# A change to a kernel

A Trainium2 kernel in Tile. Each change is traced through the code before it is run; then its result is given, and at the end why.

## The inputs

From the reference program:

~~~python
D_MODEL = 1024
BATCH = 1
SEQ = 4096
DEPTH = 1
DEC_BATCH = 1
DEC_SEQ = 32
PAST_LEN = 1024
CHUNK = 64
D_MIX = 2 * D_MODEL
SSD_WIDTH = D_MODEL
SSD_HEAD_DIM = 64
SSD_HEADS = SSD_WIDTH // SSD_HEAD_DIM
SSD_GROUPS = 2
SSD_STATE = 128
SSD_CONV_W = 4
SSD_CHUNK = CHUNK
CONV_DIM = SSD_WIDTH + 2 * SSD_GROUPS * SSD_STATE
GMLP_WIDTH = D_MIX - SSD_WIDTH
GMLP_GROUPS = 8
GMLP_GROUP_DIM = GMLP_WIDTH // GMLP_GROUPS
GMLP_CHUNK = 128
D_IN_PROJ = SSD_WIDTH + CONV_DIM + SSD_HEADS + 3 * GMLP_WIDTH
EPS = 1e-6
kernel_name = "hybrid_ssd_gmlp_stream_step"
_drawn_inputs = setup_inputs
def setup_inputs(seed: int = 0) -> dict:
    key = jax.random.key(seed)
    ks = jax.random.split(key, 24)
    f32 = jnp.float32
    nrm = lambda k, s: jax.random.normal(k, s, dtype=f32)
    dt0 = jnp.exp(jax.random.uniform(ks[10], (DEPTH, SSD_HEADS), dtype=f32,
                                     minval=np.log(1e-3), maxval=np.log(1e-1)))
    return {
        "x_prompt": nrm(ks[0], (BATCH, SEQ, D_MODEL)),
        "x_sample": nrm(ks[1], (DEC_BATCH, DEC_SEQ, D_MODEL)),
        "state_conv": nrm(ks[2], (DEPTH, DEC_BATCH, SSD_CONV_W - 1, CONV_DIM)),
        "state_ssm": 0.1 * nrm(ks[3], (DEPTH, DEC_BATCH, SSD_HEADS, SSD_HEAD_DIM, SSD_STATE)),
        "c_prompt": nrm(ks[4], (BATCH, D_MODEL)),
        "c_sample": nrm(ks[5], (DEC_BATCH, D_MODEL)),
        "w_ada": 0.3 * D_MODEL ** -0.5 * nrm(ks[6], (DEPTH, D_MODEL, 3 * D_MODEL)),
        "b_ada": 0.01 * nrm(ks[7], (DEPTH, 3 * D_MODEL)),
        "g_pre": 1.0 + 0.1 * nrm(ks[8], (DEPTH, D_MODEL)),
        "g_post": 1.0 + 0.1 * nrm(ks[9], (DEPTH, D_MODEL)),
        "w_in": D_MODEL ** -0.5 * nrm(ks[11], (DEPTH, D_MODEL, D_IN_PROJ)),
        "conv_w": SSD_CONV_W ** -0.5 * nrm(ks[12], (DEPTH, SSD_CONV_W, CONV_DIM)),
        "conv_b": 0.01 * nrm(ks[13], (DEPTH, CONV_DIM)),
        "dt_bias": dt0 + jnp.log(-jnp.expm1(-dt0)),
        "a_log": jnp.log(jax.random.uniform(ks[14], (DEPTH, SSD_HEADS), dtype=f32, minval=1.0, maxval=16.0)),
        "d_skip": 1.0 + 0.1 * nrm(ks[15], (DEPTH, SSD_HEADS)),
        "g_v": 1.0 + 0.1 * nrm(ks[16], (DEPTH, GMLP_WIDTH)),
        "beta_v": 0.01 * nrm(ks[17], (DEPTH, GMLP_WIDTH)),
        "w_s": GMLP_CHUNK ** -0.5 * nrm(ks[18], (DEPTH, GMLP_GROUPS, GMLP_CHUNK, GMLP_CHUNK)),
        "b_s": 1.0 + 0.1 * nrm(ks[19], (DEPTH, GMLP_GROUPS, GMLP_CHUNK)),
        "w_out": D_MIX ** -0.5 * nrm(ks[20], (DEPTH, D_MIX, D_MODEL)),
    }
def setup_inputs(seed=0):
    import zlib
    import numpy as np
    out = dict(_drawn_inputs(seed))
    spreads = {}
    factors = {'g_post': 3.05, 'conv_b': 2.952, 'd_skip': 8.0, 'beta_v': 5.798, 'b_s': 4.925}
    for name, (base, spread) in spreads.items():
        noise = np.random.default_rng([zlib.crc32(name.encode()), seed]).standard_normal(out[name].shape)
        drawn = base * np.exp(spread * noise) if base else spread * noise
        out[name] = __import__('jax').numpy.asarray(drawn.astype(out[name].dtype))
    for name, factor in factors.items():
        out[name] = (out[name] * factor).astype(out[name].dtype)
    return out
~~~

## The kernel

This version passes the check below. Parts that the changes do not touch are left out, as marked.

~~~python
import itertools
import math
from contextlib import ExitStack
import concourse.bass as bass
import concourse.tile as tile
from concourse import mybir
from concourse._compat import with_exitstack
from concourse.masks import make_identity
F32 = mybir.dt.float32
F16 = mybir.dt.float16
BF16 = mybir.dt.bfloat16
I32 = mybir.dt.int32
# ... lines 13 to 15 left out
P = 128
DM = 1024
KT = DM // P
HD = 64
NH = 16
EPS = 1e-6
B23 = float(2 ** 23)
V_SC = 1024.0
RSQRT_MAGIC = float(0x5F3759DF)
OFF_Z, OFF_X, OFF_B, OFF_C, OFF_DT = 0, 1024, 2048, 2304, 2560
OFF_U, OFF_V, OFF_G = 2576, 3600, 4624
R_SH, R_SC, R_GP, R_CW, R_CB, R_BV, R_GV, R_D = 0, 8, 16, 24, 72, 84, 92, 100
# ... lines 28 to 33 stand in the diff
class Work:
    pass
class Stream:
    def __init__(self, name, idx, x, y, T, Q):
        self.name, self.idx, self.x, self.y, self.T, self.Q = name, idx, x, y, T, Q
        self.nch = T // Q
        self.end = False
@with_exitstack
def hybrid_step_kernel(ctx: ExitStack, tc: tile.TileContext, io: dict, out: list):
# ... lines 43 to 50 left out
    T = 512
    NB = SEQ // T
    SB = min(3, NB - 1)
    TS = x_s.shape[0]
    prompt = Stream("p", 0, x_p, y_p[0], T, P)
    sample = Stream("s", 1, x_s, y_s[0], TS, TS)
    const = ctx.enter_context(tc.tile_pool(name="const", bufs=1))
    wk = ctx.enter_context(tc.tile_pool(name="wk", bufs=1))
    psp = ctx.enter_context(tc.tile_pool(name="psp", bufs=8, space=bass.MemoryType.PSUM))
    dram = ctx.enter_context(tc.tile_pool(name="dram", bufs=1, space=bass.MemoryType.DRAM))
    def psum(name="ps"):
        return psp.tile([P, 512], F32, tag="ps", name=name)
    def big(name):
        return wk.tile([P, DM], F32, tag="big", name=name, bufs=6)
    def wslot(shape, dt, name):
        return wk.tile(shape, dt, tag="w", name=name, bufs=4)
    def region(b, name):
        return wk.tile([P, 7, 2, 4, 256], F16, tag=f"R{b % 2}", name=name, bufs=1)
    def tmp2(st, name):
        return wk.tile([P, st.T], F32, tag="t2" + st.name, name=name, bufs=5 if st is prompt else 2)
    def small(shape, name, dt=F32, bufs=2):
        return wk.tile(shape, dt, tag="sm_" + name, name=name, bufs=bufs)
    pend = []
    clk = [0, 0]
    def later(lag, fn, *args):
        if lag == 0:
            fn(*args)
            return
        clk[1] += 1
        pend.append((clk[0] + lag, clk[1], fn, args))
    def tick():
        clk[0] += 1
        while True:
            due = sorted((p for p in pend if p[0] <= clk[0]), key=lambda p: p[:2])
            if not due:
                return
            pend.remove(due[0])
            due[0][2](*due[0][3])
# ... lines 89 to 91 left out
    def newton(dst, t, yi, a):
        nc.vector.tensor_single_scalar(yi, t.bitcast(I32), 1, op=ALU.logical_shift_right)
        nc.vector.tensor_scalar(yi, yi, -1.0, RSQRT_MAGIC, op0=ALU.mult, op1=ALU.add)
        y = yi.bitcast(F32)
        for it in range(3):
            nc.vector.tensor_mul(a, y, y)
            nc.vector.tensor_mul(a, a, t)
            nc.vector.tensor_scalar(a, a, -0.5, 1.5, op0=ALU.mult, op1=ALU.add)
            nc.vector.tensor_mul(dst if it == 2 else y, y, a)
# ... lines 101 to 113 left out
    ps = psum("ps_rows")
# ... lines 115 to 128 left out
    def phase_a(st, t0, u, lag_sq, lag, then):
        cs = (u, u + 2) if st is prompt else (0,)
        ssq = small([P, len(cs)], "ssq" + st.name)
        xt = [load_x(st, t0 + c * st.Q, st.Q, "xa") for c in cs]
        later(lag_sq, phase_a_squares, st, xt, ssq)
        later(lag, phase_a_norm, st, xt, ssq, then)
        return xt
# ... lines 136 to 139 left out
    def phase_a_norm(st, xt, ssq, then):
        Q, n, nm = st.Q, len(xt), st.name
        t = small([P, n], "nt" + nm)[0:Q]
        nc.vector.tensor_scalar(t, ssq[0:Q], 1.0 / DM, EPS, op0=ALU.mult, op1=ALU.add)
        rs = small([P, n], "nr" + nm)[0:Q]
        yi = small([P, n], "ny" + nm, I32)[0:Q]
        a = small([P, n], "na" + nm)[0:Q]
        newton(rs, t, yi, a)
        for c, x in enumerate(xt):
# ... lines 149 to 152 left out
        then(xt)
    def new_rows(st, b):
        if st is prompt:
            st.hN = region(b, "hTp")
# ... lines 157 to 163 stand in the diff
        for k in range(2):
            for c in range(n):
                i = k * n + c
                nc.tensor.transpose(ps[:, i * Q:(i + 1) * Q], xt[c][0:Q, (q + 4 * k) * P:(q + 4 * k + 1) * P],
                                    ident[0:Q, 0:Q])
        return ps
    def phase_a_split(st, ps, u, q, alt=False):
        hN, n = st.hN, 2 * P if st is prompt else st.T
        t = tmp2(prompt, "ta")
        for k in range(2):
            g, s = [x[:, st.idx, q + 4 * k:q + 4 * k + 1] for x in (gcol, scol)]
            if alt:
                nc.vector.tensor_scalar(t[:, k * n:(k + 1) * n], ps[:, k * n:(k + 1) * n], g, s, op0=ALU.mult, op1=ALU.add)
            else:
                nc.scalar.activation(t[:, k * n:(k + 1) * n], ps[:, k * n:(k + 1) * n], AF.Identity, scale=g, bias=s)
        tt = nc.vector.tensor_tensor
        if st is sample:
            tt(t[:, 2 * n:3 * n], t[:, n:2 * n], t[:, 0:n], op=ALU.subtract)
            parts = [(t[:, 0:3 * n].rearrange("p (i t) -> p i t", i=3), slice(0, 3), slice(0, n))]
        else:
            d = tmp2(prompt, "tb")
            b11, b12, b21, b22 = [t[:, i * P:(i + 1) * P] for i in range(4)]
            t2, t3, n4 = [d[:, i * P:(i + 1) * P] for i in range(3)]
            tt(t3, b22, b12, op=ALU.subtract)
            tt(t2, t3, b11, op=ALU.add)
            tt(b12, b12, b11, op=ALU.subtract)
            tt(n4, b21, t2, op=ALU.subtract)
            cs = slice(u * P, (u + 1) * P)
            parts = [(t.rearrange("p (i t) -> p i t", i=4), slice(0, 4), cs),
                     (d[:, 0:3 * P].rearrange("p (i t) -> p i t", i=3), slice(4, 7), cs)]
        for i, (src, slots, cs) in enumerate(parts):
            split(hN[:, slots, 0, q, cs], hN[:, slots, 1, q, cs], src, nc.vector if alt and i else nc.gpsimd)
    def split(hi, lo, src, eng):
        nc.scalar.activation(hi, src, AF.Copy)
        eng.tensor_tensor(lo, src, hi, op=ALU.subtract)
# ... lines 199 to 213 left out
        ps = psum("ps_ssq")
# ... lines 215 to 257 left out
    def wtile(k, s, first):
# ... lines 259 to 265 left out
        for pi in range(2):
            w0, w1 = w.f[2 * pi:2 * pi + 2]
            src = operand(s, w0[:, 0:512], w0[:, 512:1024], w1[:, 0:512], w1[:, 512:1024],
# ... lines 269 to 307 left out
    def v_tile(s, h, first):
# ... lines 309 to 320 left out
        if s == 1 and not vtmp:
            vtmp.extend(wk.tile([P, 512], F32, tag=tag, name="vtmp", bufs=n) for tag, n in (("xdtp", 1), ("xsTp", 3), ("xsTp", 3), ("xsTp", 3)))
        for qq in range(2):
            q = 2 * h + qq
            src = operand(s, vw[0][q], vw[0][q + 4], vw[1][q], vw[1][q + 4],
# ... lines 326 to 329 left out
    def o_tile(half, k2, first):
        def parts(wt):
            wf = wslot([P, 2, 512], F32, "wf")
            nc.sync.dma_start(out=wf, in_=w_out_v[:, 2 * k2:2 * k2 + 2, half * 512:half * 512 + 512])
            return [(wt[:, :, 0], wt[:, :, 1], wf)]
        return mtile(o_dram, half * 8 + k2, parts, oscale.s, first)
    order, ready = [], []
    G0 = 4
    def plan():
        def out(first, n):
            for k in range(n):
                if first and 0 <= k - G0 < KT:
                    order.append((load_wa, (2, k - G0)))
                order.append((o_tile, (k // 8, k % 8, first)))
        for b in range(NB):
            first = b == 0
# ... lines 346 to 352 stand in the diff
        while order and len(ready) < n:
            fn, args = order.pop(0)
            ready.append(fn(*args))
# ... lines 356 to 358 left out
    def mod_rows(part, kts, pg, wget):
        for kt in kts:
            wa = wget(kt)
            for half in range(2):
                nc.tensor.matmul(pg[half][0:2], sc_c[:, kt, :], wa[half],
                                 start=(kt == 0), stop=(kt == KT - 1))
    def load_wa(part, kt):
        wa = wslot([P, DM], F32, "wa")
        nc.sync.dma_start(out=wa, in_=w_ada[kt * P:(kt + 1) * P, part * DM:(part + 1) * DM])
# ... lines 368 to 370 left out
        for half in range(2):
# ... lines 372 to 412 left out
        ps = psum("ps_rows")
# ... lines 414 to 426 left out
        for half in range(2):
# ... lines 428 to 436 left out
    for half in range(2):
        vw.append([wk.tile([P, 512], F32, tag="mixp", name="vw", bufs=16) for _ in range(KT)])
# ... lines 439 to 445 left out
    ps = psum("ps_modT")
    for part in range(2):
        for ct in range(KT):
            c0 = part * 2 * KT + ct * 2
            nc.tensor.transpose(ps[:, c0:c0 + 2], mrow[part][0:2, ct * P:(ct + 1) * P], ident[0:2, 0:2])
    for part, dst, row in ((0, scol, R_SH), (1, gcol, R_SC)):
# ... lines 452 to 458 left out
    nc.vector.tensor_scalar(bnd, gcol, math.sqrt(DM), None, op0=ALU.mult)
    nc.vector.tensor_single_scalar(bnd.bitcast(I32), bnd.bitcast(I32), 0x7FFFFFFF, op=ALU.bitwise_and)
    nc.vector.tensor_single_scalar(bnd2.bitcast(I32), scol.bitcast(I32), 0x7FFFFFFF, op=ALU.bitwise_and)
# ... lines 462 to 464 left out
    ps = psum("ps_bmx")
# ... lines 466 to 469 left out
    ps = psum("ps_bm1")
# ... lines 471 to 486 left out
    sp = {}
    def sp_load(g):
        sp[g] = small([P, 2 * P], "sp")
        nc.sync.dma_start(out=sp[g], in_=sp_dram[:, g, :])
    def begin(st, kind, i):
        w, Ts = Work(), st.T
# ... lines 493 to 501 left out
        w.xp = ([wk.tile([P, Ts + 3], F32, tag="L" + st.name, name="xp", bufs=4) for _ in range(2)] if kind == "b" else
                [wk.tile([P, Ts + 3], F32, tag="xp" + st.name, name="xp", bufs=2)])
        w.ct = (8 + i, 10 + i) if kind == "b" else (i,)
        for xp, ct in zip(w.xp, w.ct):
            nc.scalar.activation(xp[:, 0:3], st.halo[:, :, ct], AF.Copy)
        w.d = [xp[:, 3:Ts + 3] for xp in w.xp]
        if kind == "p":
            w.d.append(wk.tile([P, Ts], F32, tag="zs" + st.name, name="zs", bufs=nzs))
# ... lines 510 to 534 left out
        if sample in active:
            ps_f = psum("ps_few")
            pv = ps_f[:, 0:8 * TS].rearrange("p (c a t) -> p c a t", c=4, a=2)
        for s, (name, starts, slot) in enumerate(STEPS):
# ... lines 539 to 562 left out
        if sample in active:
# ... lines 564 to 574 left out
    def conv(st, xp, ct, dst):
        Ts = st.T
# ... lines 577 to 594 left out
    def dt_stage(st):
        Q, n = st.Q, st.nch
        nm = st.name
        ps = psum("ps_dt")
# ... lines 599 to 607 left out
        tmp = tmp2(prompt, "dtt")[0:Q, 0:5 * n * NH].rearrange("q (i c h) -> q i c h", i=5, h=NH)
# ... lines 609 to 611 left out
        nc.vector.tensor_tensor(t, t, dtb[0:Q].unsqueeze(1).to_broadcast([Q, n, NH]), op=ALU.add)
# ... lines 613 to 621 left out
        nc.vector.scalar_tensor_tensor(p, p, 1.0, z, op0=ALU.add, op1=ALU.mult)
        nc.vector.tensor_scalar_max(t, t, 0.0)
# ... lines 624 to 630 stand in the diff
            return small([P, n, NH], name + nm, dt, bufs)[0:Q]
        ps = psum("ps_ac")
# ... lines 633 to 635 left out
        st.ac = t3("ac")
        nc.vector.tensor_copy(st.ac.rearrange("q c h -> q (c h)"), ps[0:Q, 0:n * NH])
        st.dc = small([P, n, NH], "dc" + nm, bufs=1)
        nc.scalar.activation(st.dc.rearrange("q c h -> q (c h)"), ps[:, 256:256 + n * NH], AF.Exp)
        st.de = t3("de")
        nc.vector.tensor_tensor(st.de, ps[0:Q, 256:256 + n * NH].rearrange("q (c h) -> q c h", h=NH),
                                st.ac, op=ALU.subtract)
        nc.scalar.activation(st.de, st.de, AF.Exp)
        later(5, dt_rows, st)
    def dt_rows(st):
        Q, n, nm = st.Q, st.nch, st.name
        ps = psum("ps_a3")
# ... lines 648 to 651 left out
        st.acd = dram.tile([NH, st.T], F32, tag="acd" + nm, name="acd" + nm, bufs=2)
# ... lines 653 to 659 left out
    def c_stage(st, g, w):
        cT = wk.tile([P, st.T], F32, tag="cT" + st.name, name="cT", bufs=2)
# ... lines 662 to 664 left out
    def bc_stage(st, g):
        Q, n, Ts, nm = st.Q, st.nch, st.T, st.name
        bT, cT = st.bT[g], st.cT[g]
        ps = psum("ps_bt")
        for c in range(n):
            nc.tensor.transpose(ps[0:Q, c * P:(c + 1) * P], bT[:, c * Q:(c + 1) * Q], ident)
        bt = wk.tile([P, n, P], F32, tag="bt" + nm, name="bt", bufs=2)
        nc.scalar.activation(bt[0:Q].rearrange("q c m -> q (c m)"), ps[0:Q, 0:n * P], AF.Copy)
        st.bt.append(bt)
        ps = psum("ps_cb")
        for c in range(n):
            sl = slice(c * Q, (c + 1) * Q)
            nc.tensor.matmul(ps[0:Q, sl], bT[:, sl], cT[:, sl], start=True, stop=True)
        cb = wk.tile([P, n, Q], F32, tag="cb" + nm, name="cb", bufs=2)
        nc.vector.tensor_tensor(cb[0:Q], ps[0:Q, 0:Ts].rearrange("q (c l) -> q c l", l=Q),
                                tri[0:Q, 0:Q].unsqueeze(1).to_broadcast([Q, n, Q]), op=ALU.mult)
        st.cb.append(cb)
    NCH = T // P
    def by_rows(ps, x, w, first, last):
        steps = [(kk, a, b) for kk in range(2) for a, b in ((0, 0), (0, 1), (1, 0))]
# ... lines 685 to 687 left out
            seq = [(c, 3 * kk + n) for kk in range(2) for ns in ((0, 1), (2,)) for c in range(NCH) for n in ns]
        for i, (c, n) in enumerate(seq):
# ... lines 690 to 695 stand in the diff
            cs = slice(ct * P, (ct + 1) * P)
            nc.tensor.matmul(pv[:, :, ct], w[:, 0, cs], x, start=(first and ct == 0), stop=False)
            nc.tensor.matmul(pv[:, 0, ct], w[:, 1, cs], x[:, 0, :], start=False, stop=(last and ct == 3))
    def by_token(ps, hi, lo):
        t = tmp2(prompt, "byt")[:, 0:4 * TS]
        nc.scalar.activation(t, lo, AF.Copy)
# ... lines 702 to 715 stand in the diff
                    acc[i, name] = psum("ps_v")
                ps, n = acc[i, name], 0
                for q in range(4):
                    for a, b in PARTS:
                        nc.tensor.matmul(ps, prompt.h[:, slot, a, q, i * P:(i + 1) * P], wt[q // 2][:, q % 2, b, :],
# ... lines 721 to 723 left out
                tick()
                tick()
            if sample in active and s in FEW:
                j, op = FEW[s]
                for q in range(4):
# ... lines 729 to 735 stand in the diff
            for j in range(2):
                ps = psum("ps_v")
                by_token(ps, ps_t[:, 4 * j * TS:4 * (j + 1) * TS], ps_t[:, (8 + 4 * j) * TS:(12 + 4 * j) * TS])
# ... lines 739 to 779 stand in the diff
        last = len(st.mix) == 15
        if not st.mix:
            st.acc = wk.tile([P, st.T], F32, tag="acc" + st.name, name="acc", bufs=1)
            nc.scalar.activation(st.acc, m, AF.Square)
        else:
            sq = tmp2(st, "sq")
            nc.scalar.activation(sq, m, AF.Square)
            if last:
                st.accb = tmp2(st, "accb").bitcast(BF16)[:, 0:st.T]
            eng = nc.vector if last and st.end else nc.gpsimd
            eng.tensor_tensor(st.accb if last else st.acc, st.acc, sq, op=ALU.add)
        st.mix[k] = m
# ... lines 792 to 813 stand in the diff
            L = w.L[hh] = w.L[hh][0:Q]
            for c in range(st.nch):
                nc.scalar.activation(L[:, c, :], L[:, c, :], AF.Relu, scale=-1.0, bias=st.ac[:, c, 2 * j + hh:2 * j + hh + 1])
        later(1, pair_exp, st, j, w)
    def pair_exp(st, j, w):
# ... lines 819 to 872 stand in the diff
                nc.tensor.matmul(ps_y[hh * HD:(hh + 1) * HD, c * Q:(c + 1) * Q],
# ... lines 874 to 887 stand in the diff
        if st is sample:
            mx = st.mx[g]
            nc.gpsimd.tensor_tensor(mx, m, mx, op=ALU.mult)
            later(3, add_mix, st, 8 + g, mx)
# ... lines 892 to 897 stand in the diff
        Q, n, Ts = st.Q, st.nch, st.T
        ps = psum("ps_sp")
        d0 = g % 4 * P
        wsT = sp[g][:, 0:P].bitcast(F16).rearrange("p (a t) -> p a t", a=2)
        for c in range(n):
# ... lines 903 to 908 stand in the diff
                                       sp[g][:, P:P + Q].unsqueeze(1).to_broadcast([P, n, Q]),
                                       op0=ALU.mult, op1=ALU.add)
    def sample_spatial(g):
        sp_load(g)
        sample.mx.append(new_mix(sample))
        spatial(sample, g, sample.mx[g])
    def finalize_mix(st):
        Ts, nm, Q, n = st.T, st.name, st.Q, st.nch
        ps = psum("ps_ms")
        nc.tensor.matmul(ps[:, 0:Ts], onesb, st.accb, start=True, stop=True)
        sb = tmp2(st, "sb")
        nc.vector.tensor_scalar_max(sb, ps[:, 0:Ts], 2.0 ** -60)
        sbi = sb.bitcast(I32)
# ... lines 922 to 924 left out
        st.msplit = []
        for i in range(16):
            later(i // 2 * 4, mix_split, st, i, st.mix[i], sb)
    def mix_split(st, i, m, sb):
# ... lines 929 to 937 stand in the diff
        st.c2 = small([P, n], "c2" + nm)[0:Q]
        t = tmp2(st, "cd")[0:Q].rearrange("q (c t) -> q c t", c=n)
        nc.vector.tensor_tensor(t, sb[0:Q].rearrange("q (c t) -> q c t", c=n),
                                ident[0:Q, 0:Q].unsqueeze(1).to_broadcast([Q, n, Q]), op=ALU.mult)
        nc.vector.tensor_reduce(st.c2, t, axis=AX.X, op=ALU.add)
        nc.vector.tensor_scalar(st.c2, st.c2, oscale.s[0:Q], None, op0=ALU.mult)
        nc.vector.tensor_mul(st.c2, st.c2, st.c2)
        nc.vector.tensor_scalar(st.c2, st.c2, EPS, None, op0=ALU.mult)
    def out_rows_last(st, c, ps):
        Q = st.Q
        t, r, a = [small([P, 1], nm)[0:Q] for nm in ("ntp", "nrp", "nap")]
        yi = small([P, 1], "nyp", I32)[0:Q]
        nc.vector.tensor_tensor(t, st.os[0:Q, c, 0:1], st.os[0:Q, c, 1:2], op=ALU.add)
        nc.vector.scalar_tensor_tensor(t, t, 1.0 / DM, st.c2[:, c:c + 1], op0=ALU.mult, op1=ALU.add)
        newton(r, t, yi, a)
# ... lines 953 to 968 stand in the diff
            w = region(i, "wl").rearrange("p i a k t -> p (i a k t)")[:, 0:8192]
            w = w.rearrange("p (j k a c) -> p j k a c", j=4, k=2, a=2)
            for k in range(4):
                nc.sync.dma_start(out=w[:, k].rearrange("p a k c -> p (a k c)"), in_=o_dram[8 + 4 * i + k])
                wt.append(w[:, k])
        st.gp = gate_row(st)
        yield
        for c in range(st.nch):
            ps = psum("ps_out")
            for k2 in range(8):
                for kk in range(2):
                    for i, (a, b) in enumerate(((0, 0), (0, 1), (1, 0))):
# ... lines 981 to 985 left out
    def out_proj(active, first, final=False):
        for st in active:
            st.os = small([P, st.nch, 2], "os" + st.name)
        ps = {}
        if final:
# ... lines 991 to 996 stand in the diff
                ps_t = psum("ps_outT")
            for k2 in range(8):
                if first and 0 <= half * 8 + k2 - G0 < KT:
                    gate_step(half * 8 + k2 - G0)
                wt = wget()
                by_rows(ps[prompt], prompt.msplit[2 * k2:2 * k2 + 2], wt, k2 == 0, k2 == 7)
                if sample in active:
                    for kk in range(2):
                        kt = 2 * k2 + kk
                        by_column(ps_t, wt[:, kk], sample.msplit[kt], kt == 0, kt == 15)
                if k2 < 7:
                    yield
            if sample in active:
                by_token(ps[sample][0], ps_t[:, 0:4 * TS], ps_t[:, 4 * TS:8 * TS])
            for st in active:
                if half == 0:
                    st.o = [big("o") for _ in range(st.nch)]
                for c in range(st.nch):
                    osl = st.o[c][0:st.Q, half * 512:half * 512 + 512]
                    nc.scalar.activation(osl, ps[st][c][0:st.Q], AF.Square,
                                         accum_out=st.os[0:st.Q, c, half:half + 1])
                    nc.scalar.activation(osl, ps[st][c][0:st.Q], AF.Copy)
            if half == 0:
                yield
        if final:
            yield from rest
# ... lines 1023 to 1029 stand in the diff
            a = small([P, n], "na" + nm)[0:Q]
            nc.vector.tensor_tensor(t, st.os[0:Q, :, 0], st.os[0:Q, :, 1], op=ALU.add)
# ... lines 1032 to 1040 stand in the diff
        nc.vector.tensor_copy(hk, st.halo.rearrange("p k c -> p (k c)"))
        ps = psum("ps_f")
        nc.tensor.transpose(ps[0:36, 0:P], hk, ident)
        hr = tmp2(prompt, "hr")[0:36, 0:P]
        nc.vector.tensor_copy(hr, ps[0:36, 0:P])
        nc.sync.dma_start(out=conv_out.rearrange("k (c p) -> (k c) p", p=P), in_=hr)
        if st is sample:
            return
        so = big("so")
        for hb in range(2):
            ps = psum("ps_f")
            for i in range(4):
                j = hb * 4 + i
                nc.tensor.transpose(ps[:, i * P:(i + 1) * P], st.H[:, j * P:(j + 1) * P], ident)
# ... lines 1055 to 1057 left out
    prompt.H = const.tile([P, DM], F32, name="Hp")
    nc.gpsimd.memset(prompt.H, 0.0)
    prompt.halo = const.tile([P, 3, 12], F32, name="halo_p")
    nc.gpsimd.memset(prompt.halo, 0.0)
    gp_dram = dram.tile([2, DM], F32, name="gp_dram")
# ... lines 1063 to 1087 left out
        for half in range(2):
# ... lines 1089 to 1102 left out
    def spatial_products():
        r_sp.extend(wk.tile([P, 4, P], F32, tag=tag, name="r_sp", bufs=1) for tag in ("xdep", "hcp"))
# ... lines 1105 to 1127 left out
    def start_sample(lag):
        st = sample
        def then(xt):
# ... lines 1131 to 1134 left out
        st.halo = const.tile([P, 3, 12], F32, name="halo_s")
# ... lines 1136 to 1139 left out
        ps = psum("ps_h")
# ... lines 1141 to 1146 left out
    def sample_state_out(j, H):
        ps = psum("ps_f")
# ... lines 1149 to 1152 left out
    def v_output():
        gv, bv = wslot([P, DM], F32, "gv"), wslot([P, DM], F32, "bv")
        nc.sync.dma_start(out=gv[0:TS], in_=io["g_v"].to_broadcast([TS, DM]))
        nc.sync.dma_start(out=bv[0:TS], in_=io["beta_v"].to_broadcast([TS, DM]))
        nc.vector.tensor_mul(gv[0:TS], gv[0:TS], sample.vn[0:TS])
        nc.vector.tensor_tensor(gv[0:TS], gv[0:TS], bv[0:TS], op=ALU.add)
        nc.gpsimd.dma_start(out=v_s_out[0, 0], in_=gv[0:TS])
    nc.vector.tensor_scalar(sc_dt, sc_dt, a_inv, None, op0=ALU.mult)
    prev = None
    if SB == 0:
        start_sample(0)
    def start_rows(b, u, lag):
        def then(xt):
# ... lines 1166 to 1173 stand in the diff
        prompt.end = b == NB - 1
        prompt.h = prompt.hN
        if b == SB:
            sample.h = sample.hN
            active.append(sample)
        if first:
            for half in range(2):
                for k in range(KT):
                    later(k // 4 + 2 * half, vscale[half].squares, k, vw[half][k])
# ... lines 1183 to 1186 left out
            later(112, oscale.total)
        if first:
# ... lines 1189 to 1212 stand in the diff
        if b + 1 == SB:
            later(20, start_sample, 12)
        for k in range(1, NSS):
            if first and k + 1 < NSS:
# ... lines 1217 to 1220 left out
            if first and b + 1 < NB and k == 8:
                for u in range(2):
                    later(6 + 13 * u, start_rows, b + 1, u, 1)
            super_step(k, active)
        if first:
            drain()
        if b == SB:
            finish(sample, conv_s[0, 0])
        prev = active
    drain()
    finish(prompt, conv_p[0, 0])
    for st in prev:
# ... lines 1233 to 1240 stand in the diff
    seq, dec = shapes["x_prompt"][1], shapes["x_sample"][1]
    return [(1, seq, DM), (1, dec, DM), (1, 1, 3, 1536), (1, 1, NH, HD, P), (1, 1, 3, 1536),
            (1, 1, NH, HD, P), (1, 1, dec, DM)]
def kernel(**inputs):
# ... lines 1245 to 1254 left out
    for i, shape in enumerate(shapes):
        outs.append(nc.dram_tensor(f"out_{i}_dram", shape, F32, kind="ExternalOutput").ap())
# ... lines 1257 to 1260 left out
~~~

## The check

Each version is built for the chip and then run in the instruction-level simulator with its race detector on. The run must end, and the outputs must be finite and agree with the reference within bounds. A version can fail by a data race, a semaphore race, a deadlock, NaN or inf, wrong values, a read of memory that it has not written, or a refusal by the build. The simulator fills memory that was never written with NaN and refuses most reads of bytes that still belong to an earlier tile. Tile gives a tile its slot at its first write; tiles of one tag take their slots in the order in which the code first writes them, while other ready work may be reordered; a deadlock over slots is found when the kernel is built.

## Change 1, to the kernel above

~~~diff
--- before.py
+++ after.py
@@ -28,6 +28,8 @@
 B11, T1, B21, B22, T2, T3, N4 = range(7)
 STEPS = [("A", True, B11), ("B", True, T1), ("A", False, T2), ("C", True, B21), ("A", False, T3),
          ("B", False, B22), ("A", False, N4)]
+STEPS_V = [("A", True, B11, 0), ("C", True, B21, 3), ("A", False, T2, 2), ("B", True, T1, 1), ("A", False, T3, 4),
+           ("B", False, B22, 5), ("A", False, N4, 6)]
 HALF = {"A": ("A", 0), "B": ("B", 0), "C": ("B", 1)}
 LEAVES = [(0, 0, False), (1, 1, False), (0, 1, False), (0, 0, True), (1, 1, True), (0, 1, True), (1, 0, False)]
 PARTS = ((0, 0), (0, 1), (1, 0))
@@ -157,7 +159,7 @@
         else:
             st.hN = wk.tile([P, 3, 2, 4, st.T], F16, tag="hTs", name="hTs", bufs=1)
     def phase_a_kt(st, xt, u, q):
-        phase_a_split(st, phase_a_transpose(st, xt, q), u, q)
+        later(1, phase_a_split, st, phase_a_transpose(st, xt, q), u, q)
     def phase_a_transpose(st, xt, q):
         Q, n = st.Q, len(xt)
         ps = psum("ps_xT")
@@ -346,7 +348,7 @@
             order.extend((wtile, (0, s, first)) for s in range(7))
             if b > 0:
                 out(b == 1, 16)
-            order.extend((v_tile, (s, h, first)) for s in range(7) for h in range(2))
+            order.extend((v_tile, (s if first else STEPS_V[s][3], h, first)) for s in range(7) for h in range(2))
             order.extend((wtile, (k, s, first)) for k in range(1, NSS) for s in range(7))
         out(NB == 1, 16 if NB - 1 == SB else 8)
     def wfetch(n):
@@ -624,7 +626,7 @@
         st.dt = t3("dt")
         nc.vector.scalar_tensor_tensor(st.dt, p, 2.0, t, op0=ALU.mult, op1=ALU.add)
         nc.vector.tensor_tensor(e, st.dt, a_bc[0:Q].unsqueeze(1).to_broadcast([Q, n, NH]), op=ALU.mult)
-        later(8, dt_cumsum, st, e)
+        later(16, dt_cumsum, st, e)
     def dt_cumsum(st, e):
         Q, n, nm = st.Q, st.nch, st.name
         def t3(name, dt=F32, bufs=1):
@@ -690,6 +692,8 @@
             kk, a, b = steps[n]
             nc.tensor.matmul(ps[c], x[kk][:, a, c * P:(c + 1) * P], w[:, kk, b, :],
                              start=(first and n == 0), stop=(last and n == 5))
+            if i % 6 == 5:
+                tick()
     def by_column(ps, w, x, first, last):
         pv = ps[:, 0:8 * TS].rearrange("p (a c t) -> p a c t", a=2, c=4)
         for ct in range(4):
@@ -702,14 +706,15 @@
         nc.vector.tensor_tensor(t, t, hi, op=ALU.add)
         for ct in range(4):
             nc.tensor.transpose(ps[0:TS, ct * P:(ct + 1) * P], t[:, ct * TS:(ct + 1) * TS], ident)
-    def v_stage(active):
+    def v_stage(active, first):
         for st in active:
             st.v = [big("v") for _ in range(st.nch)]
         acc = {}
         if sample in active:
             ps_t = psum("ps_vT")
             pv = ps_t.rearrange("p (a c t) -> p a c t", a=2, c=8)
-        for s, (name, starts, slot) in enumerate(STEPS):
+        steps = [(*x, s) for s, x in enumerate(STEPS)] if first else STEPS_V
+        for n_s, (name, starts, slot, s) in enumerate(steps):
             wt = [wget() for _ in range(2)]
             for i in range(2):
                 if starts:
@@ -729,7 +734,7 @@
                     for ct in range(4):
                         w = wt[q // 2][:, q % 2, :, ct * P:(ct + 1) * P]
                         nc.tensor.matmul(pv[:, :, 4 * j + ct], w[:, 0], sample.h[:, op, :, q, :],
-                                         start=(s == 0 and q == 0 and ct == 0), stop=False)
+                                         start=(n_s == 0 and q == 0 and ct == 0), stop=False)
                         nc.tensor.matmul(pv[:, 0, 4 * j + ct], w[:, 1], sample.h[:, op, 0, q, :],
                                          start=False, stop=(s == 6 and q == 3 and ct == 3))
         if sample in active:
@@ -739,41 +744,49 @@
                 nc.scalar.activation(sample.v[0][0:TS, j * 512:j * 512 + 512], ps[0:TS], AF.Identity,
                                      scale=sc_v[0:TS, j:j + 1])
         for st in active:
-            Q, n = st.Q, st.nch
-            mv = small([P, n, 2], "mv" + st.name)
-            for c in range(n):
-                bn = small([P, 2, 6], "bn" + st.name)
-                for half in range(2):
-                    nc.vector.bn_stats(bn[0:Q, half, :], st.v[c][0:Q, half * 512:half * 512 + 512])
-                nc.vector.bn_aggr(mv[0:Q, c, :], bn[0:Q])
-            t = small([P, n], "nt" + st.name)[0:Q]
-            r = small([P, n], "nr" + st.name)[0:Q]
-            yi = small([P, n], "ny" + st.name, I32)[0:Q]
-            a = small([P, n], "na" + st.name)[0:Q]
-            nc.vector.tensor_scalar(t, mv[0:Q, :, 1], EPS, None, op0=ALU.add)
-            newton(r, t, yi, a)
-            if st is sample:
-                st.vn = wslot([P, DM], F32, "vn")
-                nc.vector.tensor_scalar(st.vn[0:Q], st.v[0][0:Q], mv[0:Q, 0, 0:1], r[:, 0:1],
-                                        op0=ALU.subtract, op1=ALU.mult)
-            nc.vector.tensor_scalar(r, r, V_SC, None, op0=ALU.mult)
-            st.vsplit = []
-            for c in range(n):
-                later(4 * c, v_split, st, c, mv, r)
-            if st is sample:
-                st.mx = []
-                for g in range(KT):
-                    later(3 + 2 * g, sample_spatial, g)
+            mv = small([P, st.nch, 2], "mv" + st.name)
+            for c in range(st.nch):
+                later(1 + 2 * c, v_moments, st, c, mv)
+            later(1 + 2 * st.nch, v_norm, st, mv)
+    def v_moments(st, c, mv):
+        Q = st.Q
+        bn = small([P, 2, 6], "bn" + st.name)
+        for half in range(2):
+            nc.vector.bn_stats(bn[0:Q, half, :], st.v[c][0:Q, half * 512:half * 512 + 512])
+        nc.vector.bn_aggr(mv[0:Q, c, :], bn[0:Q])
+    def v_norm(st, mv):
+        Q, n = st.Q, st.nch
+        t = small([P, n], "nt" + st.name)[0:Q]
+        r = small([P, n], "nr" + st.name)[0:Q]
+        yi = small([P, n], "ny" + st.name, I32)[0:Q]
+        a = small([P, n], "na" + st.name)[0:Q]
+        nc.vector.tensor_scalar(t, mv[0:Q, :, 1], EPS, None, op0=ALU.add)
+        newton(r, t, yi, a)
+        if st is sample:
+            st.vn = wslot([P, DM], F32, "vn")
+            nc.vector.tensor_scalar(st.vn[0:Q], st.v[0][0:Q], mv[0:Q, 0, 0:1], r[:, 0:1],
+                                    op0=ALU.subtract, op1=ALU.mult)
+            v_output()
+        nc.vector.tensor_scalar(r, r, V_SC, None, op0=ALU.mult)
+        st.vsplit = []
+        for c in range(n):
+            later(3 * c, v_split, st, c, mv, r)
+        if st is sample:
+            st.mx = []
+            for g in range(KT):
+                later(4 + 2 * g, sample_spatial, g)
     def v_split(st, c, mv, r):
         Q = st.Q
         sp = st.v[c].bitcast(F16).rearrange("p (h a d) -> p h a d", h=2, a=2)
         for half in range(2):
-            t = tmp2(prompt, "vt")[0:Q]
-            nc.vector.tensor_scalar(t, st.v[c][0:Q, half * 512:half * 512 + 512], mv[0:Q, c, 0:1],
-                                    r[:, c:c + 1], op0=ALU.subtract, op1=ALU.mult)
-            nc.scalar.activation(sp[0:Q, half, 0], t, AF.Copy)
-            nc.gpsimd.tensor_tensor(sp[0:Q, half, 1], t, sp[0:Q, half, 0], op=ALU.subtract)
+            later(half, v_split_half, st, c, half, sp, mv, r)
         st.vsplit.append(sp)
+    def v_split_half(st, c, half, sp, mv, r):
+        Q = st.Q
+        t = tmp2(prompt, "vt")[0:Q]
+        nc.vector.tensor_scalar(t, st.v[c][0:Q, half * 512:half * 512 + 512], mv[0:Q, c, 0:1],
+                                r[:, c:c + 1], op0=ALU.subtract, op1=ALU.mult)
+        later(1, split, sp[0:Q, half, 0], sp[0:Q, half, 1], t, nc.gpsimd)
     def new_mix(st):
         return wk.tile([P, st.T], F32, tag="mix" + st.name, name="mix", bufs=16)
     def add_mix(st, k, m):
@@ -792,22 +805,21 @@
     def pair_x(st, j, w):
         w.xsT = wk.tile([P, st.T], F32, tag="xsT" + st.name, name="xsT", bufs=3)
         conv(st, w.xp[0], j, w.xsT)
-        lag = 15 if j == 1 else 8
-        later(lag - 8, pair_rows, st, j, w)
-        later(lag - 2, pair_decay, st, j, w)
-        later(lag, pair_xt, st, j, w)
+        lag = 7 if j == 1 else 0
+        later(lag, pair_rows, st, j, w)
+        later(lag + 4, pair_decay, st, j, w)
+        later(lag + 5, pair_xt, st, j, w)
     def pair_rows(st, j, w):
         w.L = []
         w.E = tmp2(st, "E")
         if st is sample:
             w.so = sample_state_in(j)
         for hh in range(2):
+            row = st.acd[2 * j + hh:2 * j + hh + 1, :]
             L = wk.tile([P, st.nch, st.Q], F32, tag="L" + st.name, name="L", bufs=4)
-            nc.scalar.dma_start(out=L.rearrange("p c l -> p (c l)"),
-                              in_=st.acd[2 * j + hh:2 * j + hh + 1, :].to_broadcast([P, st.T]))
+            nc.sync.dma_start(out=L.rearrange("p c l -> p (c l)"), in_=row.to_broadcast([P, st.T]))
+            nc.sync.dma_start(out=w.E[hh * HD:(hh + 1) * HD], in_=row.to_broadcast([HD, st.T]))
             w.L.append(L)
-            nc.scalar.dma_start(out=w.E[hh * HD:(hh + 1) * HD],
-                                in_=st.acd[2 * j + hh:2 * j + hh + 1, :].to_broadcast([HD, st.T]))
     def pair_decay(st, j, w):
         Q = st.Q
         for hh in range(2):
@@ -819,54 +831,58 @@
         for hh in range(2):
             nc.scalar.activation(w.L[hh], w.L[hh], AF.Exp, scale=-1.0)
         nc.scalar.activation(w.E, w.E, AF.Exp)
-        later(1, pair_mask, st, j, w)
-    def pair_mask(st, j, w):
-        for L in w.L:
-            nc.gpsimd.tensor_tensor(L, L, st.cb[j // 4][0:st.Q], op=ALU.mult)
+        for hh in range(2):
+            later(2 + hh, pair_mask, st, j, w, hh)
+    def pair_mask(st, j, w, hh):
+        nc.gpsimd.tensor_tensor(w.L[hh], w.L[hh], st.cb[j // 4][0:st.Q], op=ALU.mult)
     def pair_xt(st, j, w):
-        Q, n, Ts, nm = st.Q, st.nch, st.T, st.name
-        g = j // 4
+        Q, n = st.Q, st.nch
         ps = psum("ps_xt")
         for c in range(n):
             nc.tensor.transpose(ps[0:Q, c * P:(c + 1) * P], w.xsT[:, c * Q:(c + 1) * Q], ident)
+        later(1, pair_xdt, st, j, w, ps)
+        later(4, pair_state, st, j, w)
+    def pair_xdt(st, j, w, ps):
+        Q, n, nm = st.Q, st.nch, st.name
         w.xdt = wk.tile([P, n, P], F32, tag="xdt" + nm, name="xdt", bufs=1)[0:Q]
-        w.xde = wk.tile([P, n, P], F32, tag="xde" + nm, name="xde", bufs=1)[0:Q]
-        hs = slice(2 * j, 2 * j + 2)
-        for dst, src, f, eng in ((w.xdt, ps[0:Q, 0:n * P].rearrange("q (c m) -> q c m", c=n), st.dt, nc.vector),
-                                 (w.xde, w.xdt, st.de, nc.gpsimd)):
-            eng.tensor_tensor(dst.rearrange("q c (h p) -> q c h p", h=2),
-                              src.rearrange("q c (h p) -> q c h p", h=2),
-                              f[:, :, hs].unsqueeze(3).to_broadcast([Q, n, 2, HD]), op=ALU.mult)
-        later(4, pair_state, st, j, w)
+        pair_times(st, j, nc.vector, w.xdt, ps[0:Q, 0:n * P].rearrange("q (c m) -> q c m", c=n), st.dt)
+        later(1, pair_xde, st, j, w)
+    def pair_xde(st, j, w):
+        w.xde = wk.tile([P, st.nch, P], F32, tag="xde" + st.name, name="xde", bufs=1)[0:st.Q]
+        pair_times(st, j, nc.gpsimd, w.xde, w.xdt, st.de)
+    def pair_times(st, j, eng, dst, src, f):
+        eng.tensor_tensor(dst.rearrange("q c (h p) -> q c h p", h=2), src.rearrange("q c (h p) -> q c h p", h=2),
+                          f[:, :, 2 * j:2 * j + 2].unsqueeze(3).to_broadcast([st.Q, st.nch, 2, HD]), op=ALU.mult)
     def pair_state(st, j, w):
         n, nm = st.nch, st.name
-        g = j // 4
         ps_s = psum("ps_s")
         for c in range(n):
-            nc.tensor.matmul(ps_s[:, c * P:(c + 1) * P], st.bt[g][0:st.Q, c, :], w.xde[:, c, :],
+            nc.tensor.matmul(ps_s[:, c * P:(c + 1) * P], st.bt[j // 4][0:st.Q, c, :], w.xde[:, c, :],
                              start=True, stop=True)
         w.hc = wk.tile([P, n, P], F32, tag="hc" + nm, name="hc", bufs=1)
         if st is sample:
-            H = tmp2(prompt, "Hs")[:, 0:P]
+            w.H = tmp2(prompt, "Hs")[:, 0:P]
             ps = psum("ps_h")
             nc.tensor.transpose(ps[:, 0:P], w.so, ident)
             nc.vector.tensor_copy(w.hc[:, 0, :], ps[:, 0:P])
-            later(2, sample_state_out, j, H)
+            later(3, sample_state_out, j, w.H)
         else:
-            H = st.H[:, j * P:(j + 1) * P]
-            nc.vector.tensor_copy(w.hc[:, 0, :], H)
+            w.H = st.H[:, j * P:(j + 1) * P]
+            nc.vector.tensor_copy(w.hc[:, 0, :], w.H)
+        later(1, pair_carry, st, j, w, ps_s)
+        later(4, pair_y, st, j, w)
+    def pair_carry(st, j, w, ps_s):
+        n = st.nch
         for c in range(n):
-            nh = w.hc[:, c + 1, :] if c < n - 1 else H
+            nh = w.hc[:, c + 1, :] if c < n - 1 else w.H
             for hh in range(2):
                 hsl = slice(hh * HD, (hh + 1) * HD)
                 nc.vector.scalar_tensor_tensor(nh[:, hsl], w.hc[:, c, hsl],
                                                st.dc[:, c, 2 * j + hh:2 * j + hh + 1],
                                                ps_s[:, c * P + hh * HD:c * P + (hh + 1) * HD],
                                                op0=ALU.mult, op1=ALU.add)
-        later(4, pair_y, st, j, w)
     def pair_y(st, j, w):
-        Q, n, Ts = st.Q, st.nch, st.T
-        g = j // 4
+        Q, n = st.Q, st.nch
         ps_y = psum("ps_y")
         for c in range(n):
             for hh in range(2):
@@ -874,14 +890,19 @@
                                  w.xdt[:, c, hh * HD:(hh + 1) * HD], w.L[hh][:, c, :], start=True, stop=True)
         ps_o = psum("ps_o")
         for c in range(n):
-            nc.tensor.matmul(ps_o[:, c * Q:(c + 1) * Q], w.hc[:, c, :], st.cT[g][:, c * Q:(c + 1) * Q],
+            nc.tensor.matmul(ps_o[:, c * Q:(c + 1) * Q], w.hc[:, c, :], st.cT[j // 4][:, c * Q:(c + 1) * Q],
                              start=True, stop=True)
-        m = new_mix(st)
+        later(1, pair_sum, st, j, w, ps_y, ps_o)
+    def pair_sum(st, j, w, ps_y, ps_o):
+        Ts = st.T
+        w.m = m = new_mix(st)
         nc.vector.scalar_tensor_tensor(m, w.xsT, cols[:, R_D + j:R_D + j + 1], ps_y[:, 0:Ts], op0=ALU.mult, op1=ALU.add)
         nc.vector.tensor_tensor(w.E, ps_o[:, 0:Ts], w.E, op=ALU.mult)
-        nc.gpsimd.tensor_tensor(m, m, w.E, op=ALU.add)
-        nc.gpsimd.tensor_tensor(m, m, w.d[1], op=ALU.mult)
-        later(3, add_mix, st, j, m)
+        later(2, pair_gate, st, j, w)
+    def pair_gate(st, j, w):
+        nc.gpsimd.tensor_tensor(w.m, w.m, w.E, op=ALU.add)
+        nc.gpsimd.tensor_tensor(w.m, w.m, w.d[1], op=ALU.mult)
+        later(3, add_mix, st, j, w.m)
     def group_u(st, g, w):
         m = w.d[0]
         nc.gpsimd.tensor_tensor(m, m, w.d[1], op=ALU.mult)
@@ -892,6 +913,8 @@
             return
         mx = tmp2(st, "mx")
         spatial(st, g, mx)
+        later(2, group_mixed, st, g, m, mx)
+    def group_mixed(st, g, m, mx):
         (nc.vector if st.end and g == 7 else nc.gpsimd).tensor_tensor(m, m, mx, op=ALU.mult)
         later(3, add_mix, st, 8 + g, m)
     def spatial(st, g, mx):
@@ -903,6 +926,9 @@
             for i, (a, b) in enumerate(((0, 0), (0, 1), (1, 0))):
                 nc.tensor.matmul(ps[:, c * Q:(c + 1) * Q], st.vsplit[c][0:Q, g // 4, a, d0:d0 + P],
                                  wsT[0:Q, b, 0:Q], start=(i == 0), stop=(i == 2))
+        later(1, spatial_offset, st, g, mx, ps)
+    def spatial_offset(st, g, mx, ps):
+        Q, n, Ts = st.Q, st.nch, st.T
         nc.vector.scalar_tensor_tensor(mx.rearrange("p (c t) -> p c t", c=n),
                                        ps[:, 0:Ts].rearrange("p (c t) -> p c t", c=n),
                                        gvc[:, g:g + 1],
@@ -929,9 +955,7 @@
         t = tmp2(st, "ms")
         nc.vector.tensor_tensor(t, m, sb, op=ALU.mult)
         sp = m.bitcast(F16).rearrange("p (a t) -> p a t", a=2)
-        nc.scalar.activation(sp[:, 0, :], t, AF.Copy)
-        eng = nc.gpsimd if i % 2 else nc.vector
-        eng.tensor_tensor(sp[:, 1, :], t, sp[:, 0, :], op=ALU.subtract)
+        later(1, split, sp[:, 0, :], sp[:, 1, :], t, nc.gpsimd if i % 2 else nc.vector)
         st.msplit.append(sp)
     def mix_eps(st, sb):
         Q, n, nm = st.Q, st.nch, st.name
@@ -953,16 +977,39 @@
         o = st.o[c][0:Q]
         for half, src in ((0, o[:, 0:512]), (1, ps)):
             sl = slice(half * 512, half * 512 + 512)
-            nc.vector.scalar_tensor_tensor(o[:, sl], src, r, st.gp[0:Q, sl], op0=ALU.mult, op1=ALU.mult)
+            nc.vector.scalar_tensor_tensor(o[:, sl], src, r, st.gp[half], op0=ALU.mult, op1=ALU.mult)
             residual(st, c, o[:, sl], sl)
     def residual(st, c, o, sl):
         rs = slice(st.t0o + c * st.Q, st.t0o + (c + 1) * st.Q)
         nc.gpsimd.dma_start(out=o, in_=st.x[rs, sl], accum_op=ALU.add)
         nc.sync.dma_start(out=st.y[rs, sl], in_=o)
+    def residual_rows(st):
+        st.xr = {}
+        tags = [("L", T + 3, 4)] * 4 + [("xsT", T, 3)] * 3 + [("xdt", T, 1)]
+        for i, (tag, n, bufs) in enumerate(tags):
+            c, half = divmod(i, 2)
+            t = wk.tile([P, n], F32, tag=tag + "p", name="xr", bufs=bufs)[:, 0:512]
+            nc.sync.dma_start(out=t, in_=st.x[st.t0o + c * P:st.t0o + (c + 1) * P, half * 512:half * 512 + 512])
+            st.xr[c, half] = t
+    def out_rows(st, c, r):
+        Q = st.Q
+        o = st.o[c][0:Q]
+        for half in range(2):
+            sl = slice(half * 512, half * 512 + 512)
+            nc.vector.scalar_tensor_tensor(o[:, sl], o[:, sl], r[:, c:c + 1], st.gp[half], op0=ALU.mult, op1=ALU.mult)
+            if st is prompt:
+                nc.vector.tensor_tensor(o[:, sl], o[:, sl], st.xr[c, half], op=ALU.add)
+        if st is sample:
+            residual(st, c, o, slice(0, DM))
+            return
+        nc.gpsimd.dma_start(out=st.y[st.t0o + c * Q:st.t0o + (c + 1) * Q, :], in_=o)
     def gate_row(st):
-        g = wslot([P, DM], F32, "gp")
-        nc.sync.dma_start(out=g[0:st.Q], in_=gp_dram[st.idx:st.idx + 1, :].to_broadcast([st.Q, DM]))
-        return g
+        gp = []
+        for half, tag in enumerate(("xde", "hc")):
+            g = wk.tile([P, T], F32, tag=tag + "p", name="gp", bufs=1) if st is prompt else tmp2(prompt, "gp")
+            nc.sync.dma_start(out=g[0:st.Q], in_=gp_dram[st.idx:st.idx + 1, half * 512:half * 512 + 512].to_broadcast([st.Q, 512]))
+            gp.append(g[0:st.Q, 0:512])
+        return gp
     def out_last_half(st):
         wt = []
         for i in range(2):
@@ -991,6 +1038,10 @@
             rest = out_last_half(prompt)
             next(rest)
         for half in range(1 if final else 2):
+            if half == 1:
+                residual_rows(prompt)
+                for st in active:
+                    st.gp = gate_row(st)
             for st in active:
                 ps[st] = [psum("ps_out") for _ in range(st.nch)]
             if sample in active:
@@ -1023,7 +1074,6 @@
             return
         for st in active:
             Q, n, nm = st.Q, st.nch, st.name
-            st.gp = gate_row(st)
             t = small([P, n], "nt" + nm)[0:Q]
             r = small([P, n], "nr" + nm)[0:Q]
             yi = small([P, n], "ny" + nm, I32)[0:Q]
@@ -1032,9 +1082,7 @@
             nc.vector.scalar_tensor_tensor(t, t, 1.0 / DM, st.c2, op0=ALU.mult, op1=ALU.add)
             newton(r, t, yi, a)
             for c in range(n):
-                o = st.o[c][0:Q]
-                nc.vector.scalar_tensor_tensor(o, o, r[:, c:c + 1], st.gp[0:Q], op0=ALU.mult, op1=ALU.mult)
-                residual(st, c, o, slice(0, DM))
+                out_rows(st, c, r)
         yield
     def finish(st, conv_out):
         hk = tmp2(prompt, "hk")[:, 0:36]
@@ -1166,8 +1214,8 @@
             if u == 0:
                 new_rows(prompt, b)
             for q in range(4):
-                later(1 + (3 if b == 1 else 6) * q, phase_a_kt, prompt, xt, u, q)
-        phase_a(prompt, b * T, u, lag, lag + 3, then)
+                later((1 if b == 1 else 8) + (3 if b == 1 else 6) * q, phase_a_kt, prompt, xt, u, q)
+        phase_a(prompt, b * T, u, lag, lag + 4, then)
     for b in range(NB):
         first = b == 0
         active = [prompt]
@@ -1189,24 +1237,21 @@
             dt_stage(prompt)
         outs = out_proj(prev, b == 1) if prev is not None else iter(())
         for st in prev or ():
-            later(6, finalize_mix, st)
+            later(9, finalize_mix, st)
         if not first and b + 1 < NB:
-            later(2, start_rows, b + 1, 0, 10)
-            later(40, start_rows, b + 1, 1, 6)
+            later(2, start_rows, b + 1, 0, 6)
+            later(32, start_rows, b + 1, 1, 4)
         super_step(0, active)
         if not first:
             for st in active:
                 later(4, dt_stage, st)
         for _ in outs:
-            for _ in range(4):
-                tick()
+            pass
         if first:
             later(12, spatial_products)
             later(16, stage_squares, 1)
             later(20, stage_scale, 1)
-        v_stage(active)
-        if b == SB:
-            v_output()
+        v_stage(active, first)
         for st in active:
             st.mix = {}
             st.t0o = b * T if st is prompt else 0
@@ -1233,8 +1278,7 @@
         finalize_mix(st)
     tick()
     for _ in out_proj(prev, NB == 1, sample not in prev):
-        for _ in range(4):
-            tick()
+        tick()
 _INS = ["x_prompt", "x_sample", "state_conv", "state_ssm", "c_prompt", "c_sample", "w_ada", "b_ada", "g_pre",
         "g_post", "w_in", "conv_w", "conv_b", "dt_bias", "a_log", "d_skip", "g_v", "beta_v", "w_s", "b_s", "w_out"]
 def _outs(shapes):
~~~

### Trace

1. Hunks in order.
- `STEPS_V`: a second product order, carrying product indices 0,3,2,1,4,5,6.
- `phase_a_kt`: the split of `ps_xT` (tag `ps`) moves one tick later.
- `plan`: `v_tile` indices follow `STEPS_V` when not first.
- `dt_cumsum`: lag 8 to 16, holding `dtt` (tag `t2p`) longer.
- `by_rows`: a tick per six matmuls.
- `v_stage`: new order, with the sample start flag on `n_s`.
- `v_moments`, `v_norm`, `v_split_half`: deferred; `v_output` moves into `v_norm`.
- Pair chain: cut into `pair_xdt`, `pair_xde`, `pair_carry`, `pair_sum`, `pair_gate`; its row DMAs move to `nc.sync`.
- `group_mixed`, `spatial_offset`, `mix_split`: deferred pieces.
- `residual_rows`, `out_rows`, `gate_row`: new tiles in tags `Lp`, `xsTp`, `xdtp`, `xdep`, `hcp`, `t2p`.
- `out_proj`: `gate_row` is called at `half == 1` instead of at the end, after a call of the new `residual_rows`.
- Main loop: lags and ticks.

2. Do weights and products still match? Non-first order entries are `STEPS_V[s][3]` = 0,3,2,1,4,5,6, two tiles each. `v_stage` walks `STEPS_V` with the same `s` and takes two `wget()` per step. Product 3 is `("C", True, B21)` and product 1 is `("B", True, T1)` in both lists. Block 0 uses `STEPS` on both sides. B starts at position 3, before its second use, product 5. The evacuation (721 to 723) is left out; the printed order keeps A's own sequence 0,2,4,6 and B's 1,5. Closed as far as printed.

3. Sample accumulation in `ps_t`: the one `start` is at `n_s == 0`, which is product 0 in both orders. The Trainium skill's PSUM page says a first_mm clears the bits of the whole bank over the quadrants written, and that later matmuls onto clear bits overwrite. One clear, first in the bank, therefore serves all columns in either order. Product 6 is last in both. Closed.

4. Pair chain with lag 0: rows 0, decay 4, exp 5, `pair_xt` 5, `pair_xdt` 6, `pair_xde` 7, masks 7 and 8, `pair_state` 9, carry 10, `pair_y` 13, sum 14, gate 16, `add_mix` 19. The old chain reached `add_mix` at 16 + 3 = 19. Masks (8) precede `pair_y` (13). The sample's `w.H` is first written at 10 and read by `sample_state_out` at 12. Reads of `st.dt`, `st.de`, `st.bt` and `st.cT` come no later than before, so a new block's reassignment cannot overtake them. Closed.

5. V chain for the prompt, n = 4: moments at 1,3,5,7 and norm at 9. `v_split` is at 9,12,15,18, with halves at +0 and +1 and splits one tick after each, so the last lands at 20. For the sample: norm at 3, splits at 4 and 5, first `sample_spatial` at 7. The sample order holds. The prompt's first `group_u` tick sits in left-out lines.

6. Mix splits in the last block: `finalize_mix` runs `mix_split` 0 and 1 at once, and their `split` is emitted by the following `tick()`. Pair k2 is due at 4·k2 + 1. Ticks available are 1 + 5·k2 (four in `by_rows`, one in the caller). For k2 = 7: due 29, available 36. In inner blocks `finalize_mix` is at 9, so pair k2 is due at 10 + 4·k2 against N0 + 4·k2, where N0 is the tick count of `super_step(0)`, whose body is left out.

7. Slots. For the sample, `sb` plus two `ms` tiles exceed the two `t2s` buffers in code order. The first `ms` is released by its own `split`, which does not need the second `ms`, so other ready work frees the slot and there is no cycle. With `sample` in `prev`, two `gp` tiles sit in `t2p` (five slots) until `out_rows`. Their release needs `byt` from the same tag; `gp` ×2, `byt`, `ta` and `tb` make five. No cycle is visible.

8. `residual_rows` reads `st.t0o`, which is reassigned only after `v_stage`, so the previous block's value holds. The tiles are `[P, 515]` cut to 512 for `Lp`, and `[P, 512]` for the others. `out_rows` adds `[128, 512]` operands in SBUF on VectorE, which is legal. Closed.

9. The moved `gate_row`: who writes `gp_dram` before it is read? The read is now `in_=gp_dram[st.idx:st.idx + 1, half * 512:half * 512 + 512]`, called under `if half == 1:` before that half's `for k2 in range(8)`. Previously it was `st.gp = gate_row(st)` after both halves.

10. The gate row itself is produced inside the same generator when `first` is set: `if first and 0 <= half * 8 + k2 - G0 < KT: gate_step(half * 8 + k2 - G0)`. The call is `out_proj(prev, b == 1)`, so this happens in block 1. With `G0 = 4` and `KT = 8`:
- half 0, k2 = 0..3: index below 0, nothing.
- half 0, k2 = 4..7: `gate_step(0)` to `gate_step(3)`.
- half 1, before its loop: `gate_row(prompt)` issues two reads of `gp_dram`.
- half 1, k2 = 0..3: `gate_step(4)` to `gate_step(7)`.

`plan` confirms the split: `load_wa, (2, k - G0)` is queued for k = 4..11, so four of the eight `w_ada` row tiles of part 2 are taken only in half 1.

11. Could `gp_dram` hold the gate earlier? It is `dram.tile([2, DM], F32, name="gp_dram")`, one tile for the kernel. `mod_rows` accumulates a part over all kt, `start=(kt == 0), stop=(kt == KT - 1)`, and `gate_step` steps through kt 0..7. The body of `gate_step` is left out, but a complete gate needs `w_ada` rows 512 to 1023 of part 2, which are only consumed by steps 4 to 7. So the valid write follows the read in code order.

12. Does Tile's tracking repair this? It orders by code: a read traced before the write becomes a write-after-read, so the write waits for the read. Both prompt `gp` tiles thus come from DRAM bytes with no producer. `out_rows` would then multiply block 0's output by them. Later blocks run after the write and are sound. The last block's `out_last_half` also reads later and is sound.

13. Weighing: steps 2, 3, 4 and 8 close, and steps 5, 6 and 7 show no fault in the printed lines. Step 10 is certain on every schedule and occurs in block 1, at the start of the second half of the first output projection. The memory is DRAM that was never written; NaN in the first 512 output rows would be the consequence, but the read comes first. The forecast is a read of unwritten memory.

Verdict before the run: it reads memory that it has not written, or goes out of bounds (chance of passing: 4 in 100).

### Result

The version produced NaN or inf.

~~~text
NonfiniteError: gp_dram_648 has 65536 nan elements, 100%
~~~

## Why change 1 failed

Another version passed the same check. Against the failing version:

~~~diff
--- before.py
+++ after.py
@@ -1040,7 +1040,7 @@
         for half in range(1 if final else 2):
             if half == 1:
                 residual_rows(prompt)
-                for st in active:
+                for st in active if not first else ():
                     st.gp = gate_row(st)
             for st in active:
                 ps[st] = [psum("ps_out") for _ in range(st.nch)]
@@ -1074,6 +1074,8 @@
             return
         for st in active:
             Q, n, nm = st.Q, st.nch, st.name
+            if first:
+                st.gp = gate_row(st)
             t = small([P, n], "nt" + nm)[0:Q]
             r = small([P, n], "nr" + nm)[0:Q]
             yi = small([P, n], "ny" + nm, I32)[0:Q]
~~~

The gate row is read before it exists. In the failing version `out_proj` calls `st.gp = gate_row(st)` under `if half == 1:`, ahead of that half's `for k2 in range(8)`. With `first` true (block 1) the gate is still being built there: `gate_step(half * 8 + k2 - G0)` with `G0 = 4` runs steps 0 to 3 in half 0 and steps 4 to 7 in half 1. The gate needs all eight steps, so `gp_dram` has no complete row yet. `gate_row` reads 512 columns broadcast to 128 partitions: 128 × 512 = 65536 elements, all NaN, exactly the message's count.

The deciding rule is how Tile tracks dependences, in the order of the code: a read traced before its write gets no dependence on it. The body of `gate_step` is not printed; the message confirms that none of the bytes read had been written.

In the kernel before the change, `gate_row` came after both halves. The repair skips the early call with `for st in active if not first else ():` and adds `if first: st.gp = gate_row(st)` after them. That cures the order. On a chip the read would return whatever DRAM held, and block 0's output would be scaled by it (not run).

The trace in hindsight. Step 10 decided it, with step 11 placing the write after the read. The run reported the read as NaN data in `gp_dram`, where step 13 worded it as "a read of unwritten memory"; the cause is the same. The recount holds: gate steps 0 to 3 in half 0, 4 to 7 in half 1, `w_ada` rows 512 to 1023 still missing.

The kind of failure forecast in step 13 and in the verdict is false. Step 7 is incomplete: its five `t2p` tiles leave out `E`, `dtt`, `sb` and `ms`, among others, which share the tag. The pass of the repaired version, which keeps the early call in later blocks, settles the doubts about slots and ticks in steps 6 and 7. Steps 2, 5, 6 and 11 leaned on left-out lines.

To carry over. When a load from a DRAM scratch tile is moved earlier in a generator, find the iteration that completes the write to that tile, and run the first-block path by hand, since there the producer may be interleaved with the very loop that the load now precedes.
